# A change to a kernel

A Trainium2 kernel in raw Bass. Each change is traced through the code before it is run; then its result is given, and at the end why.

## The inputs

From the reference program:

~~~python
D_MODEL = 1024
BATCH = 1
SEQ = 256
DEPTH = 2
D_CONV = 256
CONV_WIDTH = 3
D_SSM = 256
SSM_GROUP = 16
N_SSM_GROUPS = D_SSM // SSM_GROUP
SSM_STATE = 64
DT_MIN = 1e-3
DT_MAX = 1e-1
N_Q_HEADS = 8
N_KV_HEADS = 2
HEAD_DIM = 64
D_ATTN = N_Q_HEADS * HEAD_DIM
D_KV = N_KV_HEADS * HEAD_DIM
WINDOW = 128
BLOCK = 128
N_BRANCH = 3
D_FF = 2816
ALPHA = (2 * DEPTH) ** 0.25
BETA = (8 * DEPTH) ** -0.25
LN_EPS = 1e-5
D_IN = 3 * D_CONV + D_SSM + D_ATTN + 2 * D_KV + N_BRANCH * D_MODEL
kernel_name = 'hybrid_gated_conv_s5_swa_macaron_deepnorm'
~~~

The reference program's inputs, by name, type and shape:

~~~text
x: float32 [1, 256, 1024]
ffn1_w_gate: float32 [2, 1024, 2816]
ffn1_w_up: float32 [2, 1024, 2816]
ffn1_w_down: float32 [2, 2816, 1024]
ln1_g: float32 [2, 1024]
ln1_b: float32 [2, 1024]
w_in: float32 [2, 1024, 4864]
conv_w: float32 [2, 3, 256]
conv_b: float32 [2, 256]
ssm_a_re: float32 [2, 16, 64]
ssm_a_im: float32 [2, 16, 64]
ssm_log_dt: float32 [2, 16]
ssm_b_re: float32 [2, 16, 64, 16]
ssm_b_im: float32 [2, 16, 64, 16]
ssm_c_re: float32 [2, 16, 16, 64]
ssm_c_im: float32 [2, 16, 16, 64]
ssm_d: float32 [2, 256]
ssm_w_glu: float32 [2, 256, 256]
attn_sinks: float32 [2, 8]
w_br_conv: float32 [2, 256, 1024]
w_br_ssm: float32 [2, 256, 1024]
w_br_attn: float32 [2, 512, 1024]
w_out: float32 [2, 1024, 1024]
ln2_g: float32 [2, 1024]
ln2_b: float32 [2, 1024]
ffn2_w_gate: float32 [2, 1024, 2816]
ffn2_w_up: float32 [2, 1024, 2816]
ffn2_w_down: float32 [2, 2816, 1024]
ln3_g: float32 [2, 1024]
ln3_b: float32 [2, 1024]
~~~

## The kernel

This version passes the check below. Parts that the changes do not touch are left out, as marked.

~~~python
import math
from contextlib import ExitStack
import concourse.bass as bass
from concourse import mybir
F32 = mybir.dt.float32
F32R = mybir.dt.float32r
BF16 = mybir.dt.bfloat16
ALU = mybir.AluOpType
ACT = mybir.ActivationFunctionType
AX = mybir.AxisListType
P = 128
DEPTH, D, SEQ, DFF = 2, 1024, 256, 2816
KC = D // P
NT = SEQ // P
# ... lines 15 to 25 left out
MIX0 = FFN_CHUNKS
FFN0 = (0, FFN_CHUNKS + MIX_CHUNKS)
KV, QA, QB, UU, CC, HH, BB, GATE0 = range(8)
# ... lines 29 to 32 left out
HD, HEADS = 64, 8
STATE_TILES = 8
# ... lines 35 to 51 left out
ROW_ARE, ROW_AIM, ROW_DT, ROW_CW, ROW_CB, ROW_D, N_SMALL = 0, 16, 32, 48, 60, 64, 68
class Events:
    def __init__(self, sem, layer, before=0, unit=1):
        self.sem, self.layer, self.before, self.unit = sem, layer, before, unit
    def at(self, l, n):
        return l * (self.layer * self.unit) + (n + self.before) * self.unit
# ... lines 58 to 63 left out
def trunk(nc, x, ffn1_w_gate, ffn1_w_up, ffn1_w_down, ln1_g, ln1_b, w_in, conv_w, conv_b,
# ... lines 65 to 68 left out
    with ctx:
        def sb(name, shape, dt=F32):
            return ctx.enter_context(nc.sbuf_tensor(name, shape, dt))
        def overlay(first, second):
            size = [sum(4 * math.prod(shape[1:]) for _, shape, _ in s) for s in (first, second)]
            held, brief = (second, first) if size[1] >= size[0] else (first, second)
            with ExitStack() as own:
                over = [own.enter_context(nc.sbuf_tensor(*a)) for a in brief]
            kept = [sb(*a) for a in held]
            return over + kept if held is second else kept + over
        raw = [sb(f"raw{s}", [P, CHUNK]) for s in range(SLOTS)]
        w_hi = [sb(f"w_hi{s}", [P, CHUNK], F32R) for s in range(SLOTS)]
        w_lo = [sb(f"w_lo{s}", [P, CHUNK], F32R) for s in range(SLOTS)]
        xT = sb("xT", [P, KC, 2, SEQ], F32R)
        xtok = sb("xtok", [P, NT, D])
# ... lines 84 to 96 stand in the diff
        qT, cv_c, cv_h = overlay([("qT", [P, 4, SEQ], F32)], [("cv_c", [P, 2, SEQ], F32), ("cv_h", [P, 2, SEQ], F32)])
        kz = sb("kz", [P, 2, SEQ])
        vz = sb("vz", [P, 2, 2, P])
        mask = sb("mask", [P, 2 * P])
        sinks = sb("sinks", [P, HEADS])
        mx = sb("mx", [P, 2, HEADS])
        negm = sb("negm", [P, 2, HEADS])
        esink = sb("esink", [P, 2, HEADS])
        psum_p = sb("psum_p", [P, 2, HEADS])
        rden = sb("rden", [P, 2, HEADS])
# ... lines 107 to 117 stand in the diff
        ln_rows = tp[:, 0].rearrange("p a t -> p (a t)")[0:N_LN, 0:P]
        small_rows = tp[:, 1].rearrange("p a t -> p (a t)")[0:N_SMALL, 0:P]
        dt_rows = tp[:, 1].rearrange("p a t -> p (a t)")[ROW_DT:ROW_DT + 16, P:P + 2]
        lnT = sb("lnT", [P, 6, DEPTH, KC])
        smallT = sb("smallT", [P, N_SMALL])
        sc, bnst, mv, veps, rstd = overlay(
            [("sc", [P, 7, STATE_TILES], F32)],
            [("bnst", [P, NT, 2, 6], F32), ("mv", [P, NT, 2], F32), ("veps", [P, NT], F32), ("rstd", [P, NT], F32)])
        ln_cur = sb("ln_cur", [P, 6, KC])
        in_cur = sb("in_cur", [P, 3, STATE_TILES])
        st_cur = sb("st_cur", [P, 5, STATE_TILES])
        cw_cur = sb("cw_cur", [P, 3, 2])
# ... lines 130 to 136 stand in the diff
        acc = ps[:, 0:4, :].rearrange("p (t h) n -> p t h n", t=NT)
        def sem(name):
            return ctx.enter_context(nc.semaphore(name))
        x_landed = [sem(f"x_landed{t}") for t in range(NT)]
        first_landed, first_hi, first_lo = sem("first_landed"), sem("first_hi"), sem("first_lo")
        small_landed, out_stored = sem("small_landed"), sem("out_stored")
# ... lines 143 to 188 left out
        negm_made = Events(sem("negm_made"), 1)
        exp_made = Events(sem("exp_made"), 1)
        rden_made = Events(sem("rden_made"), 1)
        probs_made = Events(sem("probs_made"), 2)
        pT_done = Events(sem("pT_done"), 6)
        pT_made = Events(sem("pT_made"), 6)
# ... lines 195 to 205 stand in the diff
        glu_sig = Events(sem("glu_sig"), 1)
        ys_made = Events(sem("ys_made"), 1)
        ys_hi = Events(sem("ys_hi"), 1)
        ys_lo = Events(sem("ys_lo"), 1)
        cz_made = Events(sem("cz_made"), 1)
        yc_made = Events(sem("yc_made"), 1)
# ... lines 212 to 218 left out
        dve_chain, pool_chain = sem("dve_chain"), sem("pool_chain")
        def cols(slot):
            return slot[:, :].rearrange("p (c n) -> p c n", c=KC)
# ... lines 222 to 227 left out
        def _(sp):
            first = [w[0].rearrange("(c p) n -> p c n", p=P) for w in (ffn1_w_gate, ffn1_w_up)]
            sp.dma_start(xtok[:, 0, :], x[0, 0:P, :]).then_inc(x_landed[0], 16)
            for n in range(2):
                sp.dma_start(paired(raw[0])[:, 0:2, n * 256:n * 256 + 256], first[n][:, 4:6, 0:256]
# ... lines 233 to 235 left out
            def load(l, k, parts, slot=None):
# ... lines 237 to 239 left out
                for dst, src in parts(raw[slot]):
# ... lines 241 to 245 left out
            def gate_up(w_gate, w_up, l, upper, c0):
                def parts(r):
# ... lines 248 to 250 left out
                return parts
            def rows(w, l, r0):
                return lambda r: [(wide(r), at_layer(w, l)[bass.ds(r0, 256)].rearrange("(c p) n -> p c n", p=P))]
            def load_norm(l, g, b):
                for n, v in enumerate((g, b)):
                    sp.dma_start(gb[:, n, :], v[bass.ds(l, 1)].to_broadcast([P, D])).then_inc(gb_landed.sem, 16)
            def load_ffn(l, f, w_gate, w_up, w_down, after_two, after_step, before_last):
                k0 = FFN0[f]
                if l == 0 and f == 0:
                    load(l, k0, lambda r: [(paired(r)[:, 2:4, n * 256:n * 256 + 256], first[n][:, 6:8, 0:256])
# ... lines 261 to 276 left out
            def q_columns(l, a):
                def parts(r):
# ... lines 279 to 284 left out
            def branch_columns(l, j):
                def parts(r):
# ... lines 287 to 293 left out
            for l in range(DEPTH):
                def params():
# ... lines 296 to 305 left out
                    sp.dma_start(sinks[:, :], attn_sinks[bass.ds(l, 1)].to_broadcast([P, HEADS])).then_inc(small, 16)
# ... lines 307 to 353 left out
        def _(pe):
            mm = nc.tensor.matmul
# ... lines 356 to 452 left out
            def ffn(l, f, norm, turn):
# ... lines 454 to 458 left out
                def half(slot, upper):
# ... lines 460 to 466 left out
                def turn_hidden(n, tiles=range(NT), bank=6):
                    pe.wait_ge(h_made.sem, h_made.at(l, n))
                    for t in tiles:
                        for m in range(2):
                            at = m * SEQ + t * P
                            last = nc.tensor.transpose(ps[:, bank, at:at + P], hid[:, t, m * P:m * P + P], ident[:, :])
                    last.then_inc(hT_done.sem, 1)
                def step(i):
                    turn_hidden(s0 + i)
                    take(l, k0 + i * 3 - 1)
                    half(2, 1)
                    take(l, k0 + i * 3)
                    return half(0, 0)
# ... lines 480 to 483 left out
                half(2, 1)
# ... lines 485 to 491 left out
                half(0, 0)
# ... lines 493 to 511 left out
            for l in range(DEPTH):
# ... lines 513 to 515 left out
                for p in range(4):
                    by_token(l, 0, 0, p, ((kv_slot, ps[:, 0, 0:SEQ], False),))
# ... lines 518 to 520 left out
                for u in range(2):
                    for ri in range(2):
                        n = (2 * u + ri) * P
                        nc.tensor.transpose(ps[:, 2, n:n + P], b_blk[:, ri, 4 * u:4 * u + 4, :], ident[:, :])
                        last = nc.tensor.transpose(ps[:, 3, n:n + P], c_in[:, u, ri, :, :], ident[:, :])
                last.then_inc(bcT_done.sem, 1)
                for p in range(4):
                    by_token(l, 0, 1, p, ((kv_slot, ps[:, 1, 0:SEQ], True),))
                def chunk(k):
                    take(l, MIX0 + k)
# ... lines 531 to 561 stand in the diff
                            last = nc.tensor.transpose(ps[:, b, n * P:n * P + P], src, ident[:, :])
# ... lines 563 to 575 stand in the diff
                pe.wait_ge(proj_read.sem, proj_read.at(l, 1))
                for t in range(NT):
                    last = nc.tensor.transpose(ps[:, 0, t * P:t * P + P], k_tok[:, t, :], ident[:, :])
                last.then_inc(kT_done.sem, 1)
                chunk(QB)
                chunk(UU)
                pe.wait_ge(proj_read.sem, proj_read.at(l, QB + 1))
# ... lines 583 to 585 left out
                for head, half in by_pairs:
                    last = mm(ps[:, head // 2, (head % 2) * SEQ:(head % 2) * SEQ + SEQ],
                              qT[half, head % 4, P:2 * P], kz[half, head // 4, :], start=True, stop=True,
                              tile_position=(half.start, 0))
                last.then_inc(scores_done.sem, 1)
                for head, half in by_pairs:
                    last = mm(ps[:, 6 + head // 4, (head % 4) * P:(head % 4) * P + P],
                              qT[half, head % 4, 0:P], kz[half, head // 4, 0:P], start=True, stop=True,
                              tile_position=(half.start, 0))
                last.then_inc(scores_done.sem, 1)
# ... lines 596 to 632 stand in the diff
                chunk(18)
                def branch(j):
                    k = MIX0 + BRANCH[j]
                    take(l, k)
                    h, w = cols(w_hi[k % SLOTS]), cols(w_lo[k % SLOTS])
                    for b, (y, kc, yc) in enumerate(((y_cs, (0, 1), 0), (y_cs, (2, 3), 0), (y_attn, (4, 5, 6, 7), 4))):
# ... lines 639 to 647 left out
                        for m in range(2):
                            o = ps[:, BRANCH_BANKS[j][b], m * SEQ:m * SEQ + SEQ]
                            n = slice(m * P, m * P + P)
                            for c in kc:
                                mm(o, h[:, c, n], y[:, c - yc, 0, :], start=c == kc[0], stop=False)
                                mm(o, h[:, c, n], y[:, c - yc, 1, :], start=False, stop=False)
                                last = mm(o, w[:, c, n], y[:, c - yc, 0, :], start=False, stop=c == kc[-1])
# ... lines 655 to 675 left out
        def _(sc_):
            act_ = nc.scalar.activation
            def split(l, k, slot=None, land=None):
                s = k % SLOTS if slot is None else slot
                n = LANDED[k] if land is None else land
                sc_.wait_ge(landed[s], l * LANDED_LAYER[s] + n)
                sc_.wait_ge(used.sem, used.at(l, k - SLOTS + 1))
                nc.scalar.copy(w_hi[s][:, :], raw[s][:, :]).then_inc(hi_made.sem, 1)
            def split_halves(l, f):
                k = FFN0[f] + 1
                sc_.wait_ge(landed[1], l * LANDED_LAYER[1] + LANDED[k])
                sc_.wait_ge(used.sem, used.at(l, k - 1 - SLOTS + 1))
                for n, made in ((slice(0, CHUNK // 2), second_hi), (slice(CHUNK // 2, CHUNK), hi_made)):
                    nc.scalar.copy(w_hi[0][:, n], raw[1][:, n]).then_inc(made.sem, 1)
            def split_first(l, f):
                sc_.wait_ge(landed[0], l * LANDED_LAYER[0] + LANDED[FFN0[f]])
                nc.scalar.copy(first_w_hi[:, :], raw[0][:, :]).then_inc(hi_made.sem, 1)
            def silu(l, n, pair, bank=4, tiles=slice(0, NT)):
                sc_.wait_ge(*pair)
                act_(act[:, tiles, :], ps[:, bank + tiles.start:bank + tiles.stop, 0:256], ACT.Silu
                     ).then_inc(silu_made.sem, 1)
            def hidden_hi(l, n, buf=0, tiles=slice(0, NT), bank=6):
                sc_.wait_ge(hT_done.sem, hT_done.at(l, n))
                tok = slice(tiles.start * P, tiles.stop * P)
                nc.scalar.copy(rows_hi[:, buf, :, tok], ps[:, bank, :].rearrange("p (m t) -> p m t", m=2)[:, :, tok]
                               ).then_inc(h_hi.sem, 1)
            def discretise(l):
                sc_.wait_ge(in_made.sem, in_made.at(l, 1))
                act_(sc[:, 0, :], in_cur[:, 2, :], ACT.Exp).then_inc(state_act.sem, 1)
                sc_.wait_ge(state_dve.sem, state_dve.at(l, 1))
                act_(st_cur[:, 0], sc[:, 1, :], ACT.Exp).then_inc(state_act.sem, 1)
                sc_.wait_ge(state_dve.sem, state_dve.at(l, 2))
                act_(st_cur[:, 2], sc[:, 2, :], ACT.Sin).then_inc(state_act.sem, 1)
                act_(sc[:, 3, :], sc[:, 2, :], ACT.Sin, scale=0.5).then_inc(state_act.sem, 1)
            def ffn(l, f, ahead):
# ... lines 711 to 716 left out
                def step(i):
                    hidden_hi(l, s0 + i)
                    split(l, k0 + i * 3 + 1, 1, LANDED[k0 + 1] + i * 16)
                    split(l, k0 + i * 3 + 2, 2, LANDED[k0 + 2] + i * 32)
                    silu(l, s0 + i + 1, pair(k0 + i * 3))
                    split(l, k0 + i * 3 + 3, 0, LANDED[k0] + i * 32 + 32)
# ... lines 723 to 725 left out
                with sc_.Fori(2, STEPS - 1) as i:
                    step(i)
                hidden_hi(l, s0 + STEPS - 1)
                split(l, k0 + FFN_CHUNKS - 2)
                split(l, k0 + FFN_CHUNKS - 1)
# ... lines 731 to 735 left out
            def x_split(ks, t):
                tok = slice(t * P, t * P + P)
                nc.scalar.copy(xT[:, ks, 0, tok], xTf[:, ks, tok]).then_inc(x_hi.sem, 1)
            def norm(l, norm_):
                def evacuate(t, p, n):
                    for c in PAIRS[p]:
                        last = act_(xTf[:, c, t * P:t * P + P], ps[:, 6 - 2 * t + c // 4, (c % 4) * P:(c % 4 + 1) * P],
# ... lines 743 to 745 left out
                    sc_.wait_ge(xTf_act.sem, xTf_act.at(l, norm_ * 6 + n))
                    x_split(slice(PAIRS[p][0], PAIRS[p][1] + 1), t)
                sc_.wait_ge(tp_upper.sem, tp_upper.at(l, norm_ * NT + 1))
                evacuate(0, 0, 1)
                evacuate(0, 1, 2)
                sc_.wait_ge(tp_made.sem, tp_made.at(l, norm_ * NT + 1))
                evacuate(0, 2, 3)
                evacuate(0, 3, 4)
                sc_.wait_ge(tp_upper.sem, tp_upper.at(l, norm_ * NT + 2))
                evacuate(1, 0, 5)
                evacuate(1, 1, 6)
                for p in (2, 3):
                    sc_.wait_ge(xTf_dve.sem, xTf_dve.at(l, norm_ * 2 + p - 1))
                    x_split(slice(PAIRS[p][0], PAIRS[p][1] + 1), 1)
            def turn_input():
                def cast(t, upper):
                    made = tp_upper if upper else tp_made
                    ks, tok = (slice(4, KC) if upper else slice(0, 4)), slice(t * P, t * P + P)
                    sc_.wait_ge(made.sem, made.at(0, t - NT + 1))
                    nc.scalar.copy(xT[:, ks, 0, tok], ps[:, 6 - 2 * t + upper, :].rearrange("p (c n) -> p c n", c=4)
                                   ).then_inc(x_hi.sem, 2)
                sc_.wait_ge(zero_made, 1)
                nc.scalar.copy(warm[:, :], zero_b[:, 0:1])
                cast(0, 1)
                sc_.wait_ge(first_landed, 32)
                nc.scalar.copy(paired(first_w_hi)[:, 0:2, :], paired(raw[0])[:, 0:2, :]).then_inc(first_hi, 1)
                cast(0, 0)
                sc_.wait_ge(landed[0], LANDED[0])
                nc.scalar.copy(paired(first_w_hi)[:, 2:4, :], paired(raw[0])[:, 2:4, :]).then_inc(hi_made.sem, 1)
# ... lines 775 to 777 left out
            for l in range(DEPTH):
                if l == 0:
                    turn_input()
                ffn(l, 0, lambda: split(l, MIX0))
                split(l, MIX0 + 1)
# ... lines 783 to 785 left out
                def read(k, dst):
                    sc_.wait_ge(used.sem, used.at(l, MIX0 + k + 1))
                    nc.scalar.copy(dst, bank(k).rearrange("p (m t) -> p m t", m=2)).then_inc(proj_read.sem, 1)
                def gate(k):
                    sc_.wait_ge(used.sem, used.at(l, MIX0 + k + 1))
                    g = k - GATE0
# ... lines 792 to 801 stand in the diff
                        last = act_(S[:, head, :], S[:, head, :], ACT.Copy, scale=rden[:, blk, head:head + 1])
                    last.then_inc(probs_made.sem, 1)
# ... lines 804 to 811 stand in the diff
                    nc.scalar.copy(y_attn[:, :, 0, blk * P:blk * P + P], ps[:, 3, :].rearrange("p (m q) -> p m q", m=4)
                                   ).then_inc(ya_hi.sem, 1)
                split(l, MIX0 + 2)
                if l == 0:
                    sc_.wait_ge(consts_made, 1)
                sc_.wait_ge(used.sem, used.at(l, MIX0 + KV + 1))
                kv = ps[:, 0:2, 0:SEQ]
                nc.scalar.copy(k_tok, kv[:, :, 0:P])
                nc.scalar.copy(vz[:, :, 0, 0:HD], kv[:, :, P:P + HD])
                nc.scalar.copy(vz[:, :, 1, HD:P], kv[:, :, P + HD:2 * P]).then_inc(proj_read.sem, 1)
                split(l, MIX0 + 3)
                sc_.wait_ge(bcT_done.sem, bcT_done.at(l, 1))
                b_ps = ps[:, 2, :].rearrange("p (u r s) -> p u r s", u=2, r=2)
                c_ps = ps[:, 3, :].rearrange("p (u r q h c) -> p u r q h c", u=2, r=2, q=4, h=2)
                nc.scalar.copy(bT[:, :, :, :], b_ps)
                cT_ = cT[:, :, :, :].rearrange("p (u q) r n -> p u q r n", u=2)
                for h in range(2):
                    half, n = slice(HD * h, HD * h + HD), slice(16 * h, 16 * h + 16)
                    nc.scalar.copy(cT_[half, :, :, 0, n], c_ps[half, :, 0, :, h, :])
                    last = nc.scalar.mul(cT_[half, :, :, 1, n], c_ps[half, :, 1, :, h, :], -1.0)
                last.then_inc(bcT_made.sem, 1)
                sc_.wait_ge(kT_done.sem, kT_done.at(l, 1))
                nc.scalar.copy(kz[0:HD, 0, :], ps[0:HD, 0, 0:SEQ])
                nc.scalar.copy(kz[HD:P, 1, :], ps[HD:P, 0, 0:SEQ]).then_inc(kz_made.sem, 1)
                read(QA, qT[:, 0:2, :])
                split(l, MIX0 + 4)
                read(QB, qT[:, 2:4, :])
                split(l, MIX0 + 5)
                read(UU, uT[:, :, :])
                split(l, MIX0 + 6)
                read(CC, cv_c[:, :, :])
                split(l, MIX0 + 7)
                states(0)
                sc_.wait_ge(negm_made.sem, negm_made.at(l, 1))
                for blk, S in ((1, S1), (0, S0)):
                    for head in range(HEADS):
                        act_(S[:, head, :], S[:, head, :], ACT.Exp, bias=negm[:, blk, head:head + 1],
                             accum_out=psum_p[:, blk, head:head + 1])
                    if blk:
                        read(HH, cv_h[:, :, :])
                        split(l, MIX0 + 8)
                act_(esink[:, :, :], esink[:, :, :], ACT.Exp).then_inc(exp_made.sem, 1)
                sc_.wait_ge(x_made.sem, x_made.at(l, 2))
                read(BB, cv_b[:, :, :])
                split(l, MIX0 + 9)
                gate(7)
                split(l, MIX0 + 10)
                states(1)
                sc_.wait_ge(rden_made.sem, rden_made.at(l, 1))
                normalise(S1, 1)
                gate(8)
# ... lines 863 to 894 stand in the diff
                gate(17)
                split(l, MIX0 + 20)
                gate(18)
                split(l, MIX0 + 21)
                def sum_hi_(j):
                    sc_.wait_ge(sum_made.sem, sum_made.at(l, j + 1))
                    if j >= 2:
                        sc_.wait_ge(used.sem, used.at(l, MIX0 + OUT[j - 2] + 1))
                    nc.scalar.copy(rows_hi[:, j % 2], hid[:, :, :]).then_inc(sum_hi.sem, 1)
                split(l, MIX0 + 22)
                sum_hi_(0)
                split(l, MIX0 + 23)
                sum_hi_(1)
                split(l, MIX0 + 24)
                sum_hi_(2)
                split(l, MIX0 + 25)
                split(l, MIX0 + 26)
# ... lines 912 to 920 left out
        def _(pool):
            links = Chain()
            tt, memset = nc.gpsimd.tensor_tensor, nc.gpsimd.memset
            memset(zero_b[:, :], 0.0).then_inc(zero_made, 1)
# ... lines 925 to 928 left out
            for tile in (mask[:, :], kz[:, :, :], vz[:, :, :, :], cT[:, :, :, :], cv_z[:, :, :]):
# ... lines 930 to 942 left out
            for l in range(DEPTH):
                pool.wait_ge(cur_made.sem, cur_made.at(l, 1))
                n = 1
                while n < SEQ:
                    k = min(STATE_TILES, 512 // n)
                    for t in range(0, STATE_TILES, k):
                        tl = slice(t, t + k)
                        c, s = rot_c[:, tl, 0:n], rot_s[:, tl, 0:n]
                        cn = rot_c[:, tl, n - 1:n].to_broadcast([P, k, n])
                        sn = rot_s[:, tl, n - 1:n].to_broadcast([P, k, n])
                        t0, t1 = (tp[:, i].rearrange("p a t -> p (a t)")[:, 0:k * n].rearrange("p (k n) -> p k n", k=k)
# ... lines 954 to 958 left out
                        tt(rot_c[:, tl, n:2 * n], t0, t1, ALU.subtract).then_inc(pool_chain, 1)
# ... lines 960 to 964 left out
                        tt(rot_s[:, tl, n:2 * n], t0, t1, ALU.add).then_inc(pool_chain, 1)
# ... lines 966 to 969 left out
                pool.wait_ge(proj_read.sem, proj_read.at(l, HH + 1))
                tt(cv_z[:, :, 2:SEQ + 2], cv_c[:, :, :], cv_h[:, :, :], ALU.mult).then_inc(cz_made.sem, 1)
# ... lines 972 to 974 left out
        def _(dve):
            links = Chain()
            tt, ts, stt = nc.vector.tensor_tensor, nc.vector.tensor_scalar, nc.vector.scalar_tensor_tensor
            copy = nc.vector.tensor_copy
            def f32(t):
                return t.bitcast(F32)
            def rest(l, k, slot=None):
                s = k % SLOTS if slot is None else slot
                dve.wait_ge(hi_made.sem, hi_made.at(l, k + 1))
                tt(w_lo[s][:, :], raw[s][:, :], f32(w_hi[s][:, :]), ALU.subtract).then_inc(lo_made.sem, 1)
            def rest_halves(l, f):
                k = FFN0[f] + 1
                def half(lower):
# ... lines 988 to 992 left out
                    tt(w_lo[0][:, n], raw[1][:, n], f32(w_hi[0][:, n]), ALU.subtract).then_inc(made.sem, 1)
# ... lines 994 to 1005 left out
            def hidden_lo(l, n, buf=0, tiles=slice(0, NT), bank=6):
                dve.wait_ge(h_hi.sem, h_hi.at(l, n))
                tok = slice(tiles.start * P, tiles.stop * P)
                tt(rows_lo[:, buf, :, tok], ps[:, bank, :].rearrange("p (m t) -> p m t", m=2)[:, :, tok],
                   f32(rows_hi[:, buf, :, tok]), ALU.subtract).then_inc(h_lo.sem, 1)
# ... lines 1011 to 1035 left out
            def x_rest(l, norm_, t, p):
                dve.wait_ge(x_hi.sem, x_hi.at(l, norm_ * 8 + 4 * t + p + 1))
                ks, tok = slice(PAIRS[p][0], PAIRS[p][1] + 1), slice(t * P, t * P + P)
                tt(xT[:, ks, 1, tok], xTf[:, ks, tok], f32(xT[:, ks, 0, tok]), ALU.subtract).then_inc(x_lo.sem, 1)
            def norm(l, norm_, k, scale, second=None, final=False, gap=None):
# ... lines 1041 to 1046 left out
                def deviation(t):
# ... lines 1048 to 1051 left out
                    ts(veps[:, t:t + 1], mv[:, t, 1:2], EPS / scale ** 2, None, ALU.add).then_inc(var_made.sem, 1)
# ... lines 1053 to 1135 left out
            def turn_input():
                def low(t, upper):
                    ks, tok = (slice(4, KC) if upper else slice(0, 4)), slice(t * P, t * P + P)
                    dve.wait_ge(x_hi.sem, x_hi.at(0, 4 * t - (6 if upper else 4)))
                    tt(xT[:, ks, 1, tok], ps[:, 6 - 2 * t + upper, :].rearrange("p (c n) -> p c n", c=4),
                       f32(xT[:, ks, 0, tok]), ALU.subtract).then_inc(x_lo.sem, 2)
# ... lines 1142 to 1154 left out
            def vectors():
                dve.wait_ge(pro_tp, 1)
                copy(lnT[:, :, :, :].rearrange("p n l c -> p (n l c)"), ps[:, 7, 0:N_LN])
                copy(smallT[:, :], ps[:, 7, P:P + N_SMALL]).then_inc(pro_small, 1)
                dve.wait_ge(pro_small, 1)
            def scaled_back(l, norm_):
                dve.wait_ge(gb_landed.sem, gb_landed.at(l, 2 * norm_ + 2))
                dve.wait_ge(tp_made.sem, tp_made.at(l, norm_ * NT + NT))
                gain, shift = (gb[:, n, :].rearrange("p (o d) -> p o d", o=1).to_broadcast([P, NT, D]) for n in (0, 1))
                tt(xtok[:, :, :], xtok[:, :, :], gain, ALU.mult).then_inc(dve_chain, 1)
                dve.wait_ge(dve_chain, links.next())
                tt(xtok[:, :, :], xtok[:, :, :], shift, ALU.add).then_inc(x_made.sem, 1)
            for l in range(DEPTH):
                if l == 0:
                    turn_input()
                    dve.wait_ge(small_landed, 16 * 12)
                    for g in range(2):
                        last = copy(small_rows[ROW_DT:ROW_DT + 16, g * HD:g * HD + HD],
                                    dt_rows[:, g:g + 1].to_broadcast([16, HD]))
                    last.then_inc(rows_made, 1)
                def currents():
                    if l == 0:
                        vectors()
                    copy(ln_cur[:, :, :], lnT[:, :, bass.ds(l, 1), :].rearrange("p n a c -> p n (a c)"))
                    copy(cw_cur[:, :, :].rearrange("p w c -> p (w c)"), smallT[:, bass.ds(l * 6 + ROW_CW, 6)])
                    copy(cb_cur[:, :], smallT[:, bass.ds(l * 2 + ROW_CB, 2)])
                    copy(d_cur[:, :], smallT[:, bass.ds(l * 2 + ROW_D, 2)])
                    states = smallT[:, 0:ROW_CW].rearrange("p (n l t) -> p n l t", n=3, l=DEPTH)
                    copy(in_cur[:, :, :], states[:, :, bass.ds(l, 1), :].rearrange("p n a t -> p n (a t)")
                         ).then_inc(in_made.sem, 1)
                def discretise():
                    lr, li = in_cur[:, 0, :], in_cur[:, 1, :]
                    mag, cos, sin, coef_r, coef_i = (st_cur[:, n, :] for n in range(5))
# ... lines 1188 to 1194 left out
                    dve.wait_ge(dve_chain, after(ts(sc[:, 5, :], sc[:, 4, :], 1.0 / TWO_PI, ROUND, ALU.mult, ALU.add)))
                    dve.wait_ge(dve_chain, after(ts(sc[:, 5, :], sc[:, 5, :], ROUND, None, ALU.subtract)))
                    for part in (TWO_PI_A, TWO_PI_B, TWO_PI_C):
                        dve.wait_ge(dve_chain, after(
                            stt(sc[:, 4, :], sc[:, 5, :], -part, sc[:, 4, :], ALU.mult, ALU.add)))
# ... lines 1200 to 1202 left out
                    dve.wait_ge(dve_chain, after(tt(sc[:, 5, :], sc[:, 5, :], sc[:, 6, :], ALU.add)))
# ... lines 1204 to 1206 left out
                    dve.wait_ge(dve_chain, after(ts(cos, sc[:, 5, :], -2.0, 1.0, ALU.mult, ALU.add)))
                    copy(rot_c[:, :, 0], cos)
                    copy(rot_s[:, :, 0], sin).then_inc(cur_made.sem, 1)
                    tt(sc[:, 6, :], mag, sin, ALU.mult)
                    dve.wait_ge(dve_chain, after(tt(sc[:, 5, :], mag, cos, ALU.mult)))
                    dve.wait_ge(dve_chain, after(ts(sc[:, 5, :], sc[:, 5, :], 1.0, None, ALU.subtract)))
                    for o, a, b, op in ((coef_r, 5, 6, ALU.add), (coef_i, 6, 5, ALU.subtract)):
                        tt(sc[:, 0, :], sc[:, a, :], lr, ALU.mult)
                        dve.wait_ge(dve_chain, after(tt(sc[:, 1, :], sc[:, b, :], li, ALU.mult)))
                        dve.wait_ge(dve_chain, after(tt(sc[:, 0, :], sc[:, 0, :], sc[:, 1, :], op)))
                        tt(o, sc[:, 0, :], sc[:, 4, :], ALU.mult).then_inc(coef_made.sem, 1)
                        if o is coef_r:
                            dve.wait_ge(coef_made.sem, coef_made.at(l, 1))
                def input_matrices():
                    nc.vector.memset(b_blk[:, :, :, :], 0.0).then_inc(zeros_made.sem, 1)
# ... lines 1222 to 1228 stand in the diff
                    tt(prod[1], b_in[:, 1], cim, ALU.mult)
                    tt(prod[2], b_in[:, 1], cre, ALU.mult)
                    tt(prod[3], b_in[:, 0], cim, ALU.mult).then_inc(dve_chain, 1)
                    dve.wait_ge(dve_chain, links.next())
                    for g in range(2):
                        half = slice(HD * g, HD * g + HD)
                        tt(b_blk[half, 0, :, 16 * g:16 * g + 16], prod[0][half], prod[1][half], ALU.subtract)
                        last = tt(b_blk[half, 1, :, 16 * g:16 * g + 16], prod[2][half], prod[3][half], ALU.add)
# ... lines 1237 to 1244 left out
                second_tile = ffn(l, 0, early, input_matrices)
                rest(l, MIX0)
                norm(l, 0, MIX0 - 1, 0.5, gap=second_tile)
                turned(l, 0)
                rest(l, MIX0 + 1)
                def turned_parts(q):
# ... lines 1251 to 1281 stand in the diff
                    band = mask[:, keys].rearrange("p (o k) -> p o k", o=1).to_broadcast([P, HEADS, k])
                    src = ps[:, bank:bank + HEADS * k // 512, :].rearrange("p b (h k) -> p (b h) k", k=k)
                    stt(S[:, :, :], src, HD ** -0.5, band, ALU.mult, ALU.add).then_inc(s_made.sem, 1)
                def attn_rest(n, blk):
                    dve.wait_ge(ya_hi.sem, ya_hi.at(l, n))
                    tok = slice(blk * P, blk * P + P)
                    tt(y_attn[:, :, 1, tok], ps[:, 3, :].rearrange("p (m q) -> p m q", m=4),
                       f32(y_attn[:, :, 0, tok]), ALU.subtract).then_inc(ya_lo.sem, 1)
                def branch_sum(j):
# ... lines 1291 to 1293 left out
                    g = gates[:, :, 2 * j:2 * j + 2, :]
# ... lines 1295 to 1298 left out
                    tt(hid[:, :, :], hid[:, :, :], act[:, :, :], ALU.add).then_inc(dve_chain, 1)
# ... lines 1300 to 1302 left out
                    tt(hid[:, :, :], hid[:, :, :], act[:, :, :], ALU.add).then_inc(sum_made.sem, 1)
                def sum_rest(j):
                    dve.wait_ge(sum_hi.sem, sum_hi.at(l, j + 1))
                    tt(rows_lo[:, j % 2], hid[:, :, :], f32(rows_hi[:, j % 2]), ALU.subtract).then_inc(sum_lo.sem, 1)
# ... lines 1307 to 1314 left out
                scaled_scores(S1, 1, 0, slice(0, 2 * P))
                scaled_scores(S0, 2, 6, slice(P, 2 * P))
                dve.wait_ge(s_made.sem, s_made.at(l, 2))
                nc.vector.tensor_reduce(mx[:, 1, :], S1[:, :, :], AX.X, ALU.max)
                lo(6)
                nc.vector.tensor_reduce(mx[:, 0, :], S0[:, :, :], AX.X, ALU.max).then_inc(dve_chain, 1)
                dve.wait_ge(dve_chain, links.next())
                both = sinks[:, :].rearrange("p (o h) -> p o h", o=1).to_broadcast([P, 2, HEADS])
# ... lines 1323 to 1326 left out
                tt(esink[:, :, :], both, negm[:, :, :], ALU.add).then_inc(negm_made.sem, 1)
# ... lines 1328 to 1333 left out
                tt(psum_p[:, :, :], psum_p[:, :, :], esink[:, :, :], ALU.add).then_inc(dve_chain, 1)
# ... lines 1335 to 1344 left out
                dve.wait_ge(proj_read.sem, proj_read.at(l, BB + 1))
                for c in range(2):
                    y = cv_c[:, c, :]
                    ts(y, cv_z[:, c, 0:SEQ], cw_cur[:, 0, c:c + 1], cb_cur[:, c:c + 1], ALU.mult, ALU.add).then_inc(dve_chain, 1)
                    dve.wait_ge(dve_chain, links.next())
                    for w in (1, 2):
                        stt(y, cv_z[:, c, w:w + SEQ], cw_cur[:, w, c:c + 1], y, ALU.mult, ALU.add).then_inc(dve_chain, 1)
                        dve.wait_ge(dve_chain, links.next())
                tt(cv_h[:, :, :], cv_c[:, :, :], cv_b[:, :, :], ALU.mult).then_inc(yc_made.sem, 1)
                attn_rest(1, 1)
                turn_in(2)
                lo(13)
# ... lines 1357 to 1363 stand in the diff
                turn_out(3)
# ... lines 1365 to 1371 stand in the diff
                last.then_inc(yd_made.sem, 1)
# ... lines 1373 to 1379 stand in the diff
                lo(20)
                lo(21)
                dve.wait_ge(proj_read.sem, proj_read.at(l, PROJ_CHUNKS))
                branch_sum(0)
                lo(22)
                sum_rest(0)
# ... lines 1386 to 1408 left out
def kernel(**inputs):
# ... lines 1410 to 1418 left out
    args.append(nc.dram_tensor("out", (1, SEQ, D), F32, kind="ExternalOutput").ap())
    trunk(nc, *args)
    return run_bass_kernel_spmd(nc, [arrays], core_ids=[0]).results[0]["out"]
~~~

## The check

Each version is built for the chip and then run in the instruction-level simulator with its race detector on. The run must end, and the outputs must be finite and agree with the reference within bounds. A version can fail by a data race, a semaphore race, a deadlock, NaN or inf, wrong values, a read of memory that it has not written, or a refusal by the build. The simulator fills memory that was never written with NaN and refuses most reads of bytes that still belong to an earlier tile.

## Change 1, to the kernel above

~~~diff
--- before.py
+++ after.py
@@ -84,13 +84,15 @@
         gates, xTf, gb = overlay(
             [("gates", [P, 3, KC, SEQ], F32)],
             [("xTf", [P, KC, SEQ], F32), ("gb", [P, 2, D], F32)])
+        probsT_first = gates[:, 2, 4:KC, :].rearrange("p c (h n) -> p (c h) n", n=P)
         probsT, rows_hi, rows_lo = overlay(
             [("probsT", [P, 2 * HEADS, P], F32)],
             [("rows_hi", [P, 2, 2, SEQ], F32R), ("rows_lo", [P, 2, 2, SEQ], F32R)])
         S1, y_attn = overlay([("S1", [P, HEADS, 2 * P], F32)], [("y_attn", [P, 4, 2, SEQ], F32R)])
-        S0, b_in, b_blk, c_in = overlay(
+        b_in = S1[:, 0, :].rearrange("p (r t c) -> p r t c", r=2, t=STATE_TILES)
+        S0, b_blk, c_in = overlay(
             [("S0", [P, HEADS, P], F32)],
-            [("b_in", [P, 2, STATE_TILES, 16], F32), ("b_blk", [P, 2, STATE_TILES, 32], F32),
+            [("b_blk", [P, 2, STATE_TILES, 32], F32),
              ("c_in", [P, 2, 2, 2, HD], F32)])
         bT, y_cs = overlay([("bT", [P, 2, 2, P], F32)], [("y_cs", [P, 4, 2, SEQ], F32R)])
         td, act, hid = overlay([("td", [P, 2, 2, SEQ], F32)], [("act", [P, 2, SEQ], F32), ("hid", [P, 2, SEQ], F32)])
@@ -107,11 +109,11 @@
         rot_c, rot_s, first_w_hi, first_w_lo = overlay(
             [("rot_c", [P, STATE_TILES, SEQ], F32), ("rot_s", [P, STATE_TILES, SEQ], F32)],
             [("first_w_hi", [P, CHUNK], F32R), ("first_w_lo", [P, CHUNK], F32R)])
-        bu = sb("bu", [P, 2, 2, SEQ])
-        sw = sb("sw", [P, 2, 2, SEQ])
+        bu = sb("bu", [P, 2, 2, 2, SEQ])
+        sw = sb("sw", [P, 2, 2, 2, SEQ])
         tp = sb("tp", [P, 2, 2, SEQ])
-        k_tok = sw[:, 0, :, 0:P]
-        uT = sb("uT", [P, 2, SEQ])
+        k_tok = sw[:, 0, 0, :, 0:P]
+        uT, zero_b = overlay([("uT", [P, 2, SEQ], F32)], [("zero_b", [P, 512], BF16)])
         cT = sb("cT", [P, STATE_TILES, 2, 32])
         cv_b, w_glu = overlay([("cv_b", [P, 2, SEQ], F32)], [("w_glu", [P, 2, 256], F32)])
         cv_z = sb("cv_z", [P, 2, SEQ + 2])
@@ -130,7 +132,6 @@
         cb_cur = sb("cb_cur", [P, 2])
         d_cur = sb("d_cur", [P, 2])
         ident = sb("ident", [P, P])
-        zero_b = sb("zero_b", [P, 512], BF16)
         mhalf = sb("mhalf", [P, 1])
         warm = sb("warm", [P, 1])
         ps = ctx.enter_context(nc.psum_tensor("ps", [P, 8, 512], F32))
@@ -195,11 +196,11 @@
         pv_done = Events(sem("pv_done"), 2)
         ya_hi = Events(sem("ya_hi"), 2)
         ya_lo = Events(sem("ya_lo"), 2)
-        bu_done = Events(sem("bu_done"), 4)
+        bu_done = Events(sem("bu_done"), 2)
         bu_made = Events(sem("bu_made"), 4)
         z_made = Events(sem("z_made"), 4)
         x_state_made = Events(sem("x_state_made"), 4)
-        c_done = Events(sem("c_done"), 4)
+        c_done = Events(sem("c_done"), 2)
         yd_made = Events(sem("yd_made"), 1)
         gelu_made = Events(sem("gelu_made"), 1)
         glu_done = Events(sem("glu_done"), 1)
@@ -531,31 +532,31 @@
                     if k >= 2:
                         pe.wait_ge(proj_read.sem, proj_read.at(l, k - 1))
                     project((MIX0 + k) % SLOTS, 4 + k % 2)
-                def input_states(q):
-                    if q >= 1:
-                        pe.wait_ge(bu_made.sem, bu_made.at(l, q))
+                def input_states(g):
+                    if g:
+                        pe.wait_ge(bu_made.sem, bu_made.at(l, 2))
+                        pe.wait_ge(pT_made.sem, pT_made.at(l, 6))
                     else:
                         pe.wait_ge(proj_read.sem, proj_read.at(l, UU + 1))
                     for ri in range(2):
-                        for t in range(2 * q, 2 * q + 2):
-                            ch = slice(32 * (t % 4), 32 * (t % 4) + 32)
-                            last = mm(ps[:, t % 2, ri * SEQ:ri * SEQ + SEQ], bT[ch, t // 4, ri, :], uT[ch, t // 4, :],
+                        for t in range(4):
+                            ch = slice(32 * t, 32 * t + 32)
+                            last = mm(ps[:, (0, 1, 6, 7)[t], ri * SEQ:ri * SEQ + SEQ], bT[ch, g, ri, :], uT[ch, g, :],
                                       start=True, stop=True, tile_position=(ch.start, 0))
                     last.then_inc(bu_done.sem, 1)
-                def output_states(q):
-                    pe.wait_ge(x_state_made.sem, x_state_made.at(l, q + 1))
-                    ct = q // 2
+                def output_states(g):
+                    pe.wait_ge(x_state_made.sem, x_state_made.at(l, 2 * g + 2))
                     for ri in range(2):
-                        for t in range(2 * q, 2 * q + 2):
-                            ch = slice(32 * (t % 4), 32 * (t % 4) + 32)
-                            last = mm(ps[ch, 2, ct * SEQ:ct * SEQ + SEQ], cT[:, t, ri, :], sw[:, ri, t % 2, :],
+                        for t in range(4):
+                            ch = slice(32 * t, 32 * t + 32)
+                            last = mm(ps[ch, 2, g * SEQ:g * SEQ + SEQ], cT[:, 4 * g + t, ri, :], sw[:, t // 2, ri, t % 2, :],
                                       start=ri == 0, stop=ri == 1, skip_group_check=True, tile_position=(0, ch.start))
                     last.then_inc(c_done.sem, 1)
-                def transpose_probs(S, parts, g0, first):
+                def transpose_probs(S, parts, g0):
                     for g in range(parts):
-                        if g0 + g >= 2:
-                            pe.wait_ge(pT_made.sem, pT_made.at(l, g0 + g - 1))
-                        b = 6 + (g0 + g) % 2
+                        if g0:
+                            pe.wait_ge(pT_made.sem, pT_made.at(l, g + 1))
+                        b = (6, 7, 0, 1)[g]
                         for n in range(4):
                             i = 4 * g + n
                             src = S[:, i // 2, (i % 2) * P:(i % 2) * P + P] if parts == 4 else S[:, i, :]
@@ -563,13 +564,14 @@
                         last.then_inc(pT_done.sem, 1)
                 def attend(blk):
                     pe.wait_ge(pT_made.sem, pT_made.at(l, 4 if blk else 6))
+                    held = probsT if blk else probsT_first
                     for m in range(4):
                         terms = [(j, kb) for kb in range(blk + 1) for j in range(2)]
                         for j, kb in terms:
                             head = m + 4 * j
                             i = 2 * head + kb if blk else head
                             half = slice(HD * j, HD * j + HD)
-                            last = mm(ps[half, 3, m * P:m * P + P], vz[:, kb, j, half], probsT[:, i, :],
+                            last = mm(ps[half, 3, m * P:m * P + P], vz[:, kb, j, half], held[:, i, :],
                                       start=kb == 0, stop=kb == blk, skip_group_check=True, tile_position=(0, half.start))
                     last.then_inc(pv_done.sem, 1)
                 chunk(QA)
@@ -596,37 +598,29 @@
                 chunk(CC)
                 pe.wait_ge(s_made.sem, s_made.at(l, 2))
                 input_states(0)
-                chunk(HH)
-                chunk(BB)
-                chunk(7)
+                for k in (HH, BB, 7, 8, 9):
+                    chunk(k)
+                pe.wait_ge(bu_made.sem, bu_made.at(l, 2))
+                pe.wait_ge(probs_made.sem, probs_made.at(l, 1))
+                transpose_probs(S1, 4, 0)
+                chunk(10)
+                chunk(11)
+                pe.wait_ge(probs_made.sem, probs_made.at(l, 2))
+                transpose_probs(S0, 2, 4)
+                attend(1)
+                output_states(0)
                 input_states(1)
-                chunk(8)
-                output_states(0)
-                chunk(9)
-                input_states(2)
-                pe.wait_ge(probs_made.sem, probs_made.at(l, 1))
-                transpose_probs(S1, 4, 0, 0)
-                chunk(10)
-                attend(1)
-                chunk(11)
-                output_states(1)
-                input_states(3)
-                pe.wait_ge(probs_made.sem, probs_made.at(l, 2))
-                transpose_probs(S0, 2, 4, 16)
-                chunk(12)
+                for k in (12, 13, 14, 15):
+                    chunk(k)
                 pe.wait_ge(ya_lo.sem, ya_lo.at(l, 1))
                 attend(0)
-                chunk(13)
-                output_states(2)
-                chunk(14)
-                chunk(15)
-                output_states(3)
+                output_states(1)
                 chunk(16)
                 pe.wait_ge(gelu_made.sem, gelu_made.at(l, 1))
                 pe.wait_ge(glu_landed.sem, glu_landed.at(l, 1))
                 for co in range(2):
                     for c in range(2):
-                        last = mm(ps[:, 0, co * SEQ:co * SEQ + SEQ], w_glu[:, c, co * P:co * P + P], sw[:, 0, c, :],
+                        last = mm(ps[:, 0, co * SEQ:co * SEQ + SEQ], w_glu[:, c, co * P:co * P + P], sw[:, 0, 0, c, :],
                                   start=c == 0, stop=c == 1)
                 last.then_inc(glu_done.sem, 1)
                 chunk(17)
@@ -792,10 +786,11 @@
                     act_(gates[:, g // 4, 2 * (g % 4):2 * (g % 4) + 2, :], bank(k).rearrange("p (m t) -> p m t", m=2),
                          ACT.Sigmoid).then_inc(proj_read.sem, 1)
                 def states(q):
-                    sc_.wait_ge(bu_done.sem, bu_done.at(l, q + 1))
-                    if q:
-                        sc_.wait_ge(x_state_made.sem, x_state_made.at(l, q))
-                    nc.scalar.copy(bu[:, :, :, :], ps[:, 0:2, :].rearrange("p b (r t) -> p b r t", r=2)
+                    sc_.wait_ge(bu_done.sem, bu_done.at(l, q // 2 + 1))
+                    if q >= 2:
+                        sc_.wait_ge(x_state_made.sem, x_state_made.at(l, q - 1))
+                    b = 6 * (q % 2)
+                    nc.scalar.copy(bu[:, q % 2], ps[:, b:b + 2, :].rearrange("p b (r t) -> p b r t", r=2)
                                    ).then_inc(bu_made.sem, 1)
                 def normalise(S, blk):
                     for head in range(HEADS):
@@ -804,8 +799,9 @@
                 def probs_out(g0, n):
                     for g in range(g0, g0 + n):
                         sc_.wait_ge(pT_done.sem, pT_done.at(l, g + 1))
-                        i = 4 * (g - g0)
-                        nc.scalar.copy(probsT[:, i:i + 4, :], ps[:, 6 + g % 2, :].rearrange("p (c n) -> p c n", c=4)
+                        b = (6, 7, 0, 1)[g - g0]
+                        held, i = (probsT_first if g0 else probsT), 4 * (g - g0)
+                        nc.scalar.copy(held[:, i:i + 4, :], ps[:, b, :].rearrange("p (c n) -> p c n", c=4)
                                        ).then_inc(pT_made.sem, 1)
                 def attn_hi(n, blk):
                     sc_.wait_ge(pv_done.sem, pv_done.at(l, n))
@@ -863,32 +859,32 @@
                 split(l, MIX0 + 11)
                 normalise(S0, 0)
                 gate(9)
+                probs_out(0, 4)
                 split(l, MIX0 + 12)
-                probs_out(0, 4)
-                states(2)
                 gate(10)
                 split(l, MIX0 + 13)
+                gate(11)
+                probs_out(4, 2)
                 attn_hi(1, 1)
-                gate(11)
+                states(2)
                 split(l, MIX0 + 14)
-                probs_out(4, 2)
+                states(3)
                 gate(12)
                 split(l, MIX0 + 15)
-                attn_hi(2, 0)
-                states(3)
                 gate(13)
                 split(l, MIX0 + 16)
                 sc_.wait_ge(yc_made.sem, yc_made.at(l, 1))
                 nc.scalar.copy(y_cs[:, 0:2, 0, :], cv_h[:, :, :]).then_inc(yc_hi.sem, 1)
                 gate(14)
                 split(l, MIX0 + 17)
+                gate(15)
+                attn_hi(2, 0)
+                split(l, MIX0 + 18)
                 sc_.wait_ge(yd_made.sem, yd_made.at(l, 1))
-                act_(sw[:, 0], td[:, 0], ACT.Gelu_apprx_tanh).then_inc(gelu_made.sem, 1)
-                gate(15)
-                split(l, MIX0 + 18)
+                act_(sw[:, 0, 0], td[:, 0], ACT.Gelu_apprx_tanh).then_inc(gelu_made.sem, 1)
+                gate(16)
                 sc_.wait_ge(glu_done.sem, glu_done.at(l, 1))
                 act_(td[:, 0], ps[:, 0, :].rearrange("p (m t) -> p m t", m=2), ACT.Sigmoid).then_inc(glu_sig.sem, 1)
-                gate(16)
                 split(l, MIX0 + 19)
                 sc_.wait_ge(ys_made.sem, ys_made.at(l, 1))
                 nc.scalar.copy(y_cs[:, 2:4, 0, :], td[:, 1]).then_inc(ys_hi.sem, 1)
@@ -1222,7 +1218,7 @@
                     dve.wait_ge(coef_made.sem, coef_made.at(l, 2))
                     dve.wait_ge(layer_landed.sem, layer_landed.at(l, 7))
                     dve.wait_ge(zeros_made.sem, zeros_made.at(l, 1))
-                    prod = [bu[:, i, j, 0:P].rearrange("p (t c) -> p t c", t=STATE_TILES) for i in range(2) for j in range(2)]
+                    prod = [bu[:, 0, i, j, 0:P].rearrange("p (t c) -> p t c", t=STATE_TILES) for i in range(2) for j in range(2)]
                     cre, cim = (st_cur[:, n, :].rearrange("p (t o) -> p t o", o=1).to_broadcast([P, STATE_TILES, 16])
                                 for n in (3, 4))
                     tt(prod[0], b_in[:, 0], cre, ALU.mult)
@@ -1251,31 +1247,31 @@
                     tl = slice(2 * q, 2 * q + 2)
                     by_cos, by_sin = (r[:, tl, :].rearrange("p t (o n) -> p t o n", o=1).to_broadcast([P, 2, 2, SEQ])
                                       for r in (rot_c, rot_s))
-                    tt(td[:, :, :, :], bu[:, :, :, :], by_cos, ALU.mult)
-                    tt(tp[:, :, :, :], bu[:, :, :, :], by_sin, ALU.mult).then_inc(dve_chain, 1)
+                    tt(td[:, :, :, :], bu[:, q % 2], by_cos, ALU.mult)
+                    tt(tp[:, :, :, :], bu[:, q % 2], by_sin, ALU.mult).then_inc(dve_chain, 1)
                     dve.wait_ge(dve_chain, links.next())
                 def turn_in(q):
                     if not q:
                         dve.wait_ge(rot_made.sem, rot_made.at(l, 1))
                     dve.wait_ge(bu_made.sem, bu_made.at(l, q + 1))
                     turned_parts(q)
-                    if q:
-                        dve.wait_ge(c_done.sem, c_done.at(l, q))
-                    tt(sw[:, 0], td[:, :, 0, :], tp[:, :, 1, :], ALU.add)
-                    tt(sw[:, 1], td[:, :, 1, :], tp[:, :, 0, :], ALU.subtract).then_inc(dve_chain, 1)
+                    if q >= 2:
+                        dve.wait_ge(c_done.sem, c_done.at(l, 1))
+                    tt(sw[:, q % 2, 0], td[:, :, 0, :], tp[:, :, 1, :], ALU.add)
+                    tt(sw[:, q % 2, 1], td[:, :, 1, :], tp[:, :, 0, :], ALU.subtract).then_inc(dve_chain, 1)
                     dve.wait_ge(dve_chain, links.next())
                 def scan(q):
                     for ri in range(2):
                         for t in range(2):
                             last = nc.vector.tensor_tensor_scan(
-                                bu[:, t, ri, :], st_cur[:, 0, 2 * q + t:2 * q + t + 1].to_broadcast([P, SEQ]),
-                                sw[:, ri, t, :], 0.0, ALU.mult, ALU.add)
+                                bu[:, q % 2, t, ri, :], st_cur[:, 0, 2 * q + t:2 * q + t + 1].to_broadcast([P, SEQ]),
+                                sw[:, q % 2, ri, t, :], 0.0, ALU.mult, ALU.add)
                     last.then_inc(z_made.sem, 1)
                 def turn_out(q):
                     dve.wait_ge(z_made.sem, z_made.at(l, q + 1))
                     turned_parts(q)
-                    tt(sw[:, 0], td[:, :, 0, :], tp[:, :, 1, :], ALU.subtract)
-                    tt(sw[:, 1], td[:, :, 1, :], tp[:, :, 0, :], ALU.add).then_inc(x_state_made.sem, 1)
+                    tt(sw[:, q % 2, 0], td[:, :, 0, :], tp[:, :, 1, :], ALU.subtract)
+                    tt(sw[:, q % 2, 1], td[:, :, 1, :], tp[:, :, 0, :], ALU.add).then_inc(x_state_made.sem, 1)
                 def scaled_scores(S, n, bank, keys):
                     dve.wait_ge(scores_done.sem, scores_done.at(l, n))
                     k = keys.stop - keys.start
@@ -1357,7 +1353,6 @@
                 scan(2)
                 turn_out(2)
                 lo(14)
-                attn_rest(2, 0)
                 turn_in(3)
                 lo(15)
                 scan(3)
@@ -1365,7 +1360,8 @@
                 lo(16)
                 dve.wait_ge(yc_hi.sem, yc_hi.at(l, 1))
                 tt(y_cs[:, 0:2, 1, :], cv_h[:, :, :], f32(y_cs[:, 0:2, 0, :]), ALU.subtract).then_inc(yc_lo.sem, 1)
-                dve.wait_ge(c_done.sem, c_done.at(l, 4))
+                attn_rest(2, 0)
+                dve.wait_ge(c_done.sem, c_done.at(l, 2))
                 for c in range(2):
                     last = stt(td[:, 0, c, :], uT[:, c, :], d_cur[:, c:c + 1], ps[:, 2, c * SEQ:c * SEQ + SEQ],
                                ALU.mult, ALU.add)
@@ -1373,7 +1369,7 @@
                 lo(17)
                 lo(18)
                 dve.wait_ge(glu_sig.sem, glu_sig.at(l, 1))
-                tt(td[:, 1], sw[:, 0], td[:, 0], ALU.mult).then_inc(ys_made.sem, 1)
+                tt(td[:, 1], sw[:, 0, 0], td[:, 0], ALU.mult).then_inc(ys_made.sem, 1)
                 lo(19)
                 dve.wait_ge(ys_hi.sem, ys_hi.at(l, 1))
                 tt(y_cs[:, 2:4, 1, :], td[:, 1], f32(y_cs[:, 2:4, 0, :]), ALU.subtract).then_inc(ys_lo.sem, 1)
~~~

### Trace

1. The hunks, in order.
 - Buffers: `probsT_first` is a view of `gates[:, 2, 4:KC]`. `b_in` moves from the S0 overlay into `S1[:, 0, :]`. `bu` and `sw` gain a leading dimension of 2. `k_tok` is re-indexed. `uT` and `zero_b` become an overlay, and the old `zero_b` allocation goes.
 - Semaphores: `bu_done` and `c_done` go from 4 to 2 per layer.
 - PE: `input_states(g)` fills banks 0, 1, 6, 7. `output_states(g)` handles four tiles into bank 2. `transpose_probs` uses banks 6, 7, 0, 1. `attend` picks its holder. The schedule of chunks 7 to 16 is rearranged.
 - ACT: `states` and `probs_out` change banks and buffers. The order from `gate(9)` to `gate(16)` changes, and gelu goes to `sw[:, 0, 0]`.
 - DVE: `prod` takes the fixed half `bu[:, 0]`, and the turns and the scan index `q % 2`. `attn_rest(2, 0)` moves behind the `yc_lo` subtraction. The wait becomes `c_done` 2.

2. Does `probsT_first` collide with gates or with `xTf`/`gb`? The overlay holds `gates` (24 KiB). `xTf` covers 0 to 8 KiB and `gb` 8 to 16 KiB, while `gates[:, 2, 4:]` covers 20 to 24 KiB. Its gate writers are g = 10 and 11, that is `gate(17)` and `gate(18)`. Both follow `attn_hi(2, 0)` on ACT, which waits `pv_done` 2, the increment of `attend(0)`. The view is 4*256 = 8*128 elements, matching heads 0..7. This holds.

3. `b_in` has 2*8*16 = 256 elements, the size of `S1[:, 0, :]`. The DVE products read it before `scaled_scores(S1, ...)` on the same engine, and the scores need PE work that follows those products through `b_blk`. In layer 1 the load would land on bytes of `y_attn[:, 0, 0]`. The printed `params()` is defined inside layer l's own loop. Layer 0's second FFN lies between the branches and that load, with its slot traffic. The load's own waits are left out. The S0 overlay is now 4096 against 2048 + 2048 bytes. The tie selects the second list, and both lists really occupy 4096 bytes, so the tie is harmless there.

4. `uT, zero_b = overlay([("uT", [P, 2, SEQ], F32)], [("zero_b", [P, 512], BF16)])`. Which one keeps its allocation? `size = [sum(4 * math.prod(shape[1:]) ...` counts 4 bytes per element whatever the dtype. For `uT` that is 4*512 = 2048, and for `zero_b` also 4*512 = 2048. `held, brief = (second, first) if size[1] >= size[0]` takes the tie, so `held` is `zero_b` and `brief` is `uT`.

5. `uT` is entered in `with ExitStack() as own`, placed at X to X+2048, and released at the end of that block. `kept = [sb(*a) for a in held]` then allocates `zero_b`, which really needs 512*2 = 1024 bytes, at X to X+1024. The reuse of released space from X is what every overlay here relies on. The next printed allocation is `cT = sb("cT", [P, STATE_TILES, 2, 32])`, 8*2*32*4 = 2048 bytes. Nothing live holds X+1024 onward, so `cT` begins at X+1024. `uT[:, 1, :]` (X+1024 to X+2048) is then exactly the first 1024 bytes of `cT`. Each state tile has 2*32*4 = 256 bytes, so these are `cT[:, 0:4]`.

6. Are the two live at once? ACT writes `cT_[half, :, :, 0, n]` and `[..., 1, n]`, ending in `last.then_inc(bcT_made.sem, 1)`. Later on the same queue `read(UU, uT[:, :, :])` writes all 2048 bytes of `uT`. PE later runs `mm(ps[ch, 2, ...], cT[:, 4 * g + t, ri, :], sw[...])`. For g = 0, t = 0..3 it loads `cT[:, 0..3]`, which now contains channel values of u instead of C. No printed line writes `cT` between `read(UU)` and that matmul. g = 1 reads `cT[:, 4..7]` at X+2048 onward, which is intact.

7. Could this appear as a race, NaN or refusal first? The PE read follows `pe.wait_ge(proj_read.sem, proj_read.at(l, UU + 1))` in `input_states(0)`, so the clobbering write is ordered before it. The two ACT writes are on one queue, which the Trainium skill describes as strict FIFO for ScalarE. Whether a semaphore also separates their completions is not traced here. The bytes are initialised fp32 and the projection values are finite. Operand shapes are legal. `uT` itself remains right for its readers, since `cT` is not written again before the `d_cur` step in that layer. Early use of `zero_b` (`warm`, the memset) touches only X to X+1024.

8. PSUM of the states: scores use banks 0..3 and 6, 7, and `s_made` 2 is waited before `input_states(0)`. Tiles t = 0..3 are four row tiles in four different banks, 0, 1, 6, 7, so the Trainium skill's PSUM warning on different row tiles in one bank is respected. `states(0)` reads banks 0:2, `states(1)` 6:8. PE waits `bu_made` 2 before the transposes into 6, 7, 0, 1. S0's transposes wait `pT_made` 1 and 2 for banks 6 and 7. `input_states(1)` waits `pT_made` 6. All four banks are clear then.

9. Buffers `bu` and `sw`: `states(2)` waits `x_state_made` 1 and `states(3)` waits 2, so `turn_out(0)` and `turn_out(1)` have read their halves. `turn_in(2)` and `turn_in(3)` wait `c_done` 1, which comes after both halves of `sw` were consumed. Gelu into `sw[:, 0, 0]` follows `yd_made`, which follows `c_done` 2. The counts per layer are 2 and 2, matching the `Events` constants.

10. Is there a cycle? PE reaches the S1 transposes after chunk 9. ACT can by then issue `gate(9)` and enter `probs_out(0, 4)`. Chunks 10 and 11 need splits 10 and 11 and gates 8 and 9, all earlier on ACT. `gate(10)`, `split(13)` and `gate(11)` need only chunks 10 and 11. `probs_out(4, 2)` gives `pT_made` 6, `attend(1)` gives `pv_done` 1, then `input_states(1)` gives `bu_done` 2 for `states(2)`. On DVE, `attn_rest(1, 1)` needs `attn_hi(1, 1)`, which comes before `states(2)`. Near the end, `attn_hi(2, 0)` needs `attend(0)`, which waits `ya_lo` 1, already given. `output_states(1)` needs `turn_out(3)`, whose preceding `lo(15)` needs chunk 12 only. `gate(16)` precedes the `glu_done` wait and chunk 16 precedes PE's gelu wait. Nothing printed closes a cycle. DVE lines 1335 to 1344 are left out.

11. Weighing. The schedule, banks and double buffers hold on the printed lines. The overlay tie, computed at 4 bytes for a BF16 tensor, leaves `uT` with only 1024 reserved bytes, and `read(UU)` overwrites `cT[:, 0:4]` on every schedule in both layers. Half the SSM channels are formed with u in place of C, and that passes through gelu and the GLU into the branch sum. Finite but wrong outputs are forecast. A race report on the overlapping ACT writes is the lesser possibility.

Verdict before the run: it gives wrong values (chance of passing: 4 in 100).

### Result

The version read memory that it had not written, or went out of bounds.

~~~text
RuntimeError: Attempt to read data for sbuf tensor cT (id: 54) accessed memory that's potentially conflicting with
  - uT (line 76, 
~~~

## Trying a fix

Steps 4 to 6 found this fault. The message's `cT` (id 54) is the tensor read, and `uT` (line 76, where the message is cut) is the tensor that step 5 places over `cT[:, 0:4]`. The list with `uT` must keep the allocation.

~~~diff
--- before.py
+++ after.py
@@ -114,5 +114,5 @@
         tp = sb("tp", [P, 2, 2, SEQ])
         k_tok = sw[:, 0, 0, :, 0:P]
-        uT, zero_b = overlay([("uT", [P, 2, SEQ], F32)], [("zero_b", [P, 512], BF16)])
+        zero_b, uT = overlay([("zero_b", [P, 512], BF16)], [("uT", [P, 2, SEQ], F32)])
         cT = sb("cT", [P, STATE_TILES, 2, 32])
         cv_b, w_glu = overlay([("cv_b", [P, 2, SEQ], F32)], [("w_glu", [P, 2, 256], F32)])
~~~

Both sizes still count as 2048, so the tie holds the second list, now `uT`, and `cT` starts past all its bytes. The returned order is `zero_b`, then `uT`. SBUF use grows by 1024 bytes; with three slots of 8 KiB the printed tensors total about 207.2 KiB, under the roughly 208 usable. A late read of `zero_b` or an early load of `b_in` on a left-out line could still fail, but passing is likelier. Chance of passing: 80 in 100.

The patched version failed with a data race.

~~~text
RaceCondition: Single-core race (core 0)
WRITE(td) without proper synchronization with prior op READ(td) which is DVE instruction #204, but this WRITE is only synchronized with DVE instructions through #203.
Prior Instruction I-6457 : DVE TensorTensor wait:S[dve_chain]>=44 out=[dt.float32@sw_set:[[2048, 128], [1, 512]]] in=[dt.float32@td_set:[[1024, 128], [512, 2], [1, 256]], dt.float32@tp_set+256:[[1024, 128], [512, 2], [1, 256]]] op=AluOpType.subtract 
Current Instruction I-6462 : DVE TensorTensor wait:S[bu_made]>=4 out=[dt.float32@td_set:[[1024, 128], [1, 1024]]] in=[dt.float32@bu_set+1024:[[2048, 128], [1, 1024]], dt.float32@rot_c_set+1536:[[2048, 128], [256, 2], [0, 2], [1, 256]]] op=AluOpType.mult 
~~~

### A second try, on top of the first

The first fault is gone, and a race that it hid now shows. The prior I-6457 subtracts into `sw_set` at offset 0, so it is the first half-step of `turn_out(2)`, DVE #204. The current I-6462 reads `bu_set+1024` and `rot_c_set+1536` = 6 * 256, so it is the `td` write of `turn_in(3)`, synchronised only through #203. Its one wait is `bu_made` 4. `states(3)` used to wait `x_state_made` 3 before that increment; the change's `x_state_made.at(l, q - 1)` makes it 2, enough for its half of `bu` but not for the single `td` and `tp`. The move of `attn_rest(2, 0)` leaves no substitute. `turn_in` must wait for the preceding `turn_out`. Placing the wait there also covers q = 1 and 2 and keeps the double buffering.

~~~diff
--- before.py
+++ after.py
@@ -1254,4 +1254,6 @@
                     if not q:
                         dve.wait_ge(rot_made.sem, rot_made.at(l, 1))
+                    else:
+                        dve.wait_ge(x_state_made.sem, x_state_made.at(l, q))
                     dve.wait_ge(bu_made.sem, bu_made.at(l, q + 1))
                     turned_parts(q)
~~~

The increment of `x_state_made` sits on the second subtraction or addition of `turn_out(q - 1)`, after the first, so the wait covers both readers of `td` and `tp`. It names an earlier DVE instruction, so it closes no cycle, and the next increment comes after it. No space is added. A further race among the views over `gates`, `S1` or PSUM could still be hidden, since the run stopped in layer 0. Chance of passing: 80 in 100.

The patched version passed the check.

The runs confirm both cures together, in the simulator alone (not on a chip). The wait restores the order the change dropped; no run tested it for q = 1 or 2 alone. "leaves no substitute" blames the move of `attn_rest(2, 0)` wrongly: its wait, `ya_hi` 2, followed no `turn_out(2)` before the change either. "three slots of 8 KiB" is inferred, since the lines that set `SLOTS` and `CHUNK` are left out. The cost is 1024 bytes of SBUF.

## Why change 1 failed

The check's own rule decides the first message: most reads of bytes that belong to another tile are refused, this one among them, before any output is compared. Before the change `uT` and `zero_b` had separate allocations, so the 4 bytes that `overlay` counts per BF16 element could do no harm there.

A chip would be harmed, by the addresses the code itself assigns: the first four state tiles would be multiplied by projection values instead of C (not run).

The second fault rests on the race detector's rule for two DVE instructions such as these: a write needs a synchronised order after an earlier read of the same bytes, also on one engine. `td` and `tp` have one copy for all q. They had borrowed their order from the wait that ACT made to protect `bu`. Once `bu` had two halves, that wait could reach one step further back, and the scratch tiles needed a wait of their own. The runs do not show whether a chip would meet this race between two instructions of one engine.

The trace in hindsight. Steps 4 to 6 reached the first cause. Step 7 chose the wrong outcome. It argued that "The bytes are initialised fp32 and the projection values are finite" and treated that as excluding a refusal. The check states separately that the simulator refuses most reads of bytes still belonging to an earlier tile.

Step 9 is incomplete. It checked `bu` and `sw` but not `td` and `tp`, and so missed the race of the second run. Step 11 then wrongly says that the schedule holds, and it repeats the wrong outcome of step 7. It also passed over q = 1: `states(1)` now waits only for `bu_done`, so its own wait no longer carries the order after `turn_out(0)` into `bu_made` 2. For q = 2 that order is still there: `output_states(0)` waits for `x_state_made` 2 before `input_states(1)`, which `states(2)` awaits. No run reported that pair; the left-out lines between the two may order it. The patched version has a wait for it in any case.

To carry over. When tensors of different dtypes enter a hand-written overlay, compare the helper's size formula with the real bytes and work out which list a tie keeps. If another tensor's write precedes a read of shared bytes, test the checker's ownership rule before forecasting wrong values. When a buffer is doubled and its wait relaxed, look for single-copy scratch that relied on the same wait.
